# A change to a kernel

A Trainium2 kernel in raw Bass. Each change is traced through the code before it is run; then its result is given, and at the end why.

## The inputs

From the reference program:

~~~python
D_MODEL = 1024
BATCH = 1
SEQ = 2048
DEPTH = 1
CHUNK = 64
ROPE_THETA = 10000.0
EPS = 1e-6
NEG_INF = -1e30
ATT_HEAD_DIM = 64
ATT_WIDTH = D_MODEL // 2
ATT_HEADS = ATT_WIDTH // ATT_HEAD_DIM
ATT_KV_HEADS = ATT_HEADS // 4
ATT_GROUP = ATT_HEADS // ATT_KV_HEADS
KV_WIDTH = ATT_KV_HEADS * ATT_HEAD_DIM
WINDOW = 128
WINDOW_CHUNKS = WINDOW // CHUNK
WIN_KEYS = WINDOW_CHUNKS * CHUNK
HGRN_WIDTH = D_MODEL - ATT_WIDTH
HGRN_EXPAND = 128
HGRN_HEADS = HGRN_WIDTH // HGRN_EXPAND
HGRN_HEAD_K = HGRN_EXPAND
HGRN_HEAD_V = HGRN_WIDTH // HGRN_HEADS
D_MIX = ATT_WIDTH + HGRN_WIDTH
_IN_SIZES = (ATT_WIDTH, KV_WIDTH, KV_WIDTH, ATT_WIDTH,
             HGRN_WIDTH, HGRN_WIDTH, HGRN_WIDTH, HGRN_WIDTH)
P_IN = int(sum(_IN_SIZES))
SPLIT_POINTS = tuple(int(v) for v in np.cumsum(_IN_SIZES)[:-1])
kernel_name = "hybrid_swa_sink_hgrn2_block"
_drawn_inputs = setup_inputs
def setup_inputs(seed: int = 0) -> dict:
    key = jax.random.key(seed)
    ks = jax.random.split(key, 8)
    x = jax.random.normal(ks[0], (BATCH, SEQ, D_MODEL), jnp.float32)
    w_norm_pre = 1.0 + 0.01 * jax.random.normal(ks[1], (DEPTH, D_MODEL), jnp.float32)
    w_in = jax.random.normal(ks[2], (DEPTH, D_MODEL, P_IN), jnp.float32) * D_MODEL ** -0.5
    attn_sinks = 0.5 * jax.random.normal(ks[3], (DEPTH, ATT_HEADS), jnp.float32)
    hgrn_lb = 0.1 * jax.random.normal(ks[4], (DEPTH + 1, HGRN_WIDTH), jnp.float32)
    hgrn_norm = 1.0 + 0.01 * jax.random.normal(ks[5], (DEPTH, HGRN_HEAD_V), jnp.float32)
    w_out = jax.random.normal(ks[6], (DEPTH, D_MIX, D_MODEL), jnp.float32) * D_MIX ** -0.5
    w_norm_post = 1.0 + 0.01 * jax.random.normal(ks[7], (DEPTH, D_MODEL), jnp.float32)
    return {"x": x, "w_norm_pre": w_norm_pre, "w_in": w_in, "attn_sinks": attn_sinks,
            "hgrn_lb": hgrn_lb, "hgrn_norm": hgrn_norm, "w_out": w_out,
            "w_norm_post": w_norm_post}
def setup_inputs(seed=0):
    import zlib
    import numpy as np
    out = dict(_drawn_inputs(seed))
    spreads = {}
    factors = {'w_norm_pre': 3.397, 'attn_sinks': 64.0, 'hgrn_norm': 37.797, 'w_norm_post': 46.243}
    for name, (base, spread) in spreads.items():
        noise = np.random.default_rng([zlib.crc32(name.encode()), seed]).standard_normal(out[name].shape)
        drawn = base * np.exp(spread * noise) if base else spread * noise
        out[name] = __import__('jax').numpy.asarray(drawn.astype(out[name].dtype))
    for name, factor in factors.items():
        out[name] = (out[name] * factor).astype(out[name].dtype)
    return out
~~~

## The kernel

This version passes the check below. Parts that the changes do not touch are left out, as marked.

~~~python
import math
from contextlib import ExitStack
import numpy as np
import concourse.bass as bass
from concourse import mybir
FP32 = mybir.dt.float32
FP32R = mybir.dt.float32r
INT32 = mybir.dt.int32
ALU = mybir.AluOpType
ACT = mybir.ActivationFunctionType
AX = mybir.AxisListType
P = 128
SEQ, D_MODEL = 2048, 1024
N = 512
TILES = SEQ // N
KT = D_MODEL // P
CHUNK = 64
CHUNKS = N // CHUNK
PAIRS = N // P
HEADS = 4
QT = 4
EPS = 1e-6
NEG_INF = -1e30
SCALE = 0.125
ROPE_THETA = 10000.0
K_TILE, V_TILE = 0, 1
# ... lines 27 to 29 left out
WT = OUT0 + KT
ROPE_TILES = [K_TILE] + [Q0 + j for j in range(QT)]
RAW_SLOTS = 4
SPLIT_SLOT = [s for r in (4, 4, 4, 4, 4, 4, 4, 3, 3) for s in range(r)]
# ... lines 34 to 36 left out
XSQ = [s for s in range(PAIR0 + 3, OUT0) if (s - 1 - H0) % 4 != 0][:KT]
MIXA = {SCORES0 + CHUNKS + 3: (0, 1), SCORES0 + CHUNKS + 4: (2, 3)}
H_PARTS = {OUT0 + 1: (0, 1, 2), OUT0 + 2: (3, 4, 5), OUT0 + 3: (6, 7)}
XSUM = 2
def forget(h):
    return H0 + 4 * h
def query(h):
    return H0 + 4 * h + 1
def value(h):
    return H0 + 4 * h + 2
def gate(h):
    return H0 + 4 * h + 3
def before(w, slot):
    return next(v for v in range(w - 1, w - WT - 1, -1) if slot[v % WT] == slot[w])
def split_at(s):
    return [w for w in (s + 2, s + 3) if w - s == (2 if w % WT in (0, 1, 2, 31, 32, 33) else 3)]
def splits(t, s):
    return [t * WT + w for w in split_at(s) if t * WT + w < FRESH]
LATE = 6
FRESH = WT + LATE
DVE_LOW = range(H0 + 8, WT)
FIRST_SPLIT = 2
FIRST_SQUARES = (0, 2, 4, 6, 1, 3)
FIRST_POOL = 3
Y_POOL = (0, 2)
class Count:
    def __init__(self, sem, per_tile):
        self.sem, self.per_tile = sem, per_tile
    def start(self, engine):
        engine.sem_inc(self.sem, self.per_tile)
    def after(self, tile, i):
        assert -self.per_tile <= i < self.per_tile
        return tile * self.per_tile + (self.per_tile + i + 1)
def hybrid_block(nc, x, x_rows, weights, cos, sin, vectors, w_post, squares, out, kept):
    ctx = ExitStack()
    with ctx:
        def sb(name, shape, dt=FP32):
            return ctx.enter_context(nc.sbuf_tensor(name, [P] + shape, dt))
        def sem(name):
            return ctx.enter_context(nc.semaphore(name))
# ... lines 77 to 85 left out
        v_t = sb("v_t", [CHUNK + N])
        cos_t, sin_t = sb("cos_t", [N]), sb("sin_t", [N])
        f_a, f_b, f_c, f_d = (sb(f"f_{c}", [N]) for c in "abcd")
        g_a, g_b = sb("g_a", [N]), sb("g_b", [N])
        q_mid, k_mid = sb("q_mid", [N]), sb("k_mid", [N])
# ... lines 91 to 117 left out
        s_stats = sb("s_stats", [5, 4])
        top, s_max, s_sum, s_inv, sink_d = (s_stats[:, i, :] for i in range(5))
        o_sq, o_scale = v_r, v_r
        o_sq_hi, o_sq_lo = mix_hi[:, KT - 1, :], mix_lo[:, KT - 1, :]
        pair_state = h_mix[:, :].rearrange("p (q n) -> p q n", q=PAIRS)
        y_stats = sb("y_stats", [16])
        y_sq, y_bias, y_scale = y_stats[:, 0:8], y_stats[:, 8:12], y_stats[:, 12:16]
        eps = sb("eps", [1])
        bank = [ctx.enter_context(nc.psum_tensor(f"bank{i}", [P, N], FP32)) for i in range(8)]
        score_b, probs_b, att_b, tok_b, pair_b = bank[3:]
        def acc(w):
            return bank[w % 3]
        y_bank = (score_b, bank[2], bank[0], bank[1]), (probs_b, att_b, tok_b, pair_b)
        x_quarter = [sem(f"x_quarter{k}") for k in range(0, KT, 2)]
        tables_loaded = sem("tables_loaded")
        w_loaded = [sem(f"w_loaded{i}") for i in range(RAW_SLOTS)]
        w_saved = [sem(f"w_saved{i}") for i in range(max(SPLIT_SLOT) + 1)]
        w_ready = [sem(f"w_ready{i}") for i in range(max(SPLIT_SLOT) + 1)]
        swapped = [sem(f"swapped{i}") for i in range(2)]
        res_loaded = sem("res_loaded")
        stored = [sem(f"stored{i}") for i in range(2)]
        def count(name, per_tile):
            return Count(sem(name), per_tile)
        tile_done = count("tile_done", WT - 2)
        x_summed, y_done = count("x_summed", 1), count("y_done", 8)
        scored, turned, weighed = (count(n, CHUNKS) for n in ("scored", "turned", "weighed"))
        k_turned, v_turned, a_done, u_done = (count(n, HEADS) for n in ("k_turned", "v_turned", "a_done", "u_done"))
        o_done, o_summed = count("o_done", HEADS), count("o_summed", HEADS)
        hi_split = count("hi_split", WT)
        gate_ln, gate_sig = (count(n, QT + HEADS) for n in ("gate_ln", "gate_sig"))
        f_ln, f_sig, f_log, f_exp = (count(n, HEADS) for n in ("f_ln", "f_sig", "f_log", "f_exp"))
        p_exp, p_turned = count("p_exp", CHUNKS), count("p_turned", CHUNKS)
        k_ready, v_ready, o_squared, o_rstd = (count(n, HEADS) for n in ("k_ready", "v_ready", "o_squared", "o_rstd"))
        mixa_hi, mixh_hi = count("mixa_hi", QT), count("mixh_hi", HEADS)
        x_squared, h_hi_done = count("x_squared", KT), count("h_hi_done", KT)
        y_squared, x_rstd, y_rstd = count("y_squared", 8), count("x_rstd", 1), count("y_rstd", 4)
        act_step = count("act_step", 2 * (QT + HEADS) + 2 * HEADS + HEADS + 1 + 4)
        tile_read = count("tile_read", OUT0)
        roped = count("roped", len(ROPE_TILES))
        gate_arg = count("gate_arg", QT + HEADS)
        f_gate, f_scan = count("f_gate", HEADS), count("f_scan", HEADS)
        a_masked, state_done, o_gated, head_mixed = (count(n, HEADS) for n in ("a_masked", "state_done", "o_gated", "head_mixed"))
        m_sub, p_inv, gated = (count(n, CHUNKS) for n in ("m_sub", "p_inv", "gated"))
        h_lo_done = count("h_lo_done", KT)
        gate_done = count("gate_done", QT + HEADS)
        f_arg, f_d_scaled = count("f_arg", HEADS), count("f_d_scaled", HEADS)
        y_read, y_biased, finished = count("y_read", 8), count("y_biased", 1), count("finished", 8 - len(Y_POOL))
        dve_step = count("dve_step", 1 + len(ROPE_TILES) + CHUNKS * 4 + 1 + HEADS * 8)
        dve_setup, lb_step = sem("dve_setup"), sem("lb_step")
        act_setup, sum_step, vec_loaded = sem("act_setup"), sem("sum_step"), sem("vec_loaded")
        lo_split = count("lo_split", WT)
        k_mid_done, o_low = count("k_mid_done", HEADS), count("o_low", HEADS)
        p_normed = count("p_normed", CHUNKS)
        mixa_lo, mixh_lo = count("mixa_lo", QT), count("mixh_lo", HEADS)
        x_added = count("x_added", KT - 1)
        y_scaled, finished_pool = count("y_scaled", 2), count("finished_pool", 2)
        pool_sum = sem("pool_sum")
        def loaded(sems, uses, tile, i, n=1):
            return (sems, tile * (16 * n * uses) + 16 * n * (i + 1))
        def wait_raw(engine, i):
            engine.wait_ge(w_loaded[i % RAW_SLOTS], 16 * (i // RAW_SLOTS + 1))
        def uses(slot, start, end):
            return sum(SPLIT_SLOT[i % WT] == slot for i in range(start, end))
        def wait_saved(engine, i):
            slot = SPLIT_SLOT[i % WT]
            engine.wait_ge(w_saved[slot], 32 * uses(slot, LATE, min(i, FRESH)))
        def wait_slot(engine, tile, w):
            v = before(w, SPLIT_SLOT)
            if v % WT in (OUT0 + 3, WT - 1):
                engine.wait_ge(y_done.sem, y_done.after(tile, (3 if v % WT == OUT0 + 3 else 7) - (8 if v < 0 else 0)))
            else:
                place = v % WT - (v % WT > OUT0 + 3)
                engine.wait_ge(tile_done.sem, tile_done.after(tile, place - (tile_done.per_tile if v < 0 else 0)))
        def wait_split(engine, tile, w):
            slot, i = SPLIT_SLOT[w], tile * WT + w
            if i < FRESH:
                engine.wait_ge(lo_split.sem, lo_split.after(tile, w))
            else:
                engine.wait_ge(w_ready[slot], 32 * uses(slot, FRESH, i + 1))
        def chunk(c, n=1):
            return slice(c * CHUNK, (c + n) * CHUNK)
        def by_pair(ap):
            return ap.rearrange("p (q n) -> p q n", q=PAIRS)
        def pair(p):
            return slice(p * P, (p + 1) * P)
        block = ctx.enter_context(nc.Block())
        @block.sync
        def _(sp):
            def load_x(tile, k):
                if k == 0:
                    sp.wait_ge(h_lo_done.sem, h_lo_done.after(tile - 1, -1))
                    sp.wait_ge(x_squared.sem, x_squared.after(tile - 1, -1))
                    sp.wait_ge(finished.sem, finished.after(tile - 2, -1))
                    sp.wait_ge(finished_pool.sem, finished_pool.after(tile - 2, -1))
                sp.dma_start(x_in[:, k:k + 2, :],
                             x[bass.ts(tile, P), k * N:(k + 2) * N].rearrange("p (k n) -> p k n", n=N)).then_inc(x_quarter[k // 2], 16)
            def load_raw(i):
                if i >= RAW_SLOTS:
                    sp.wait_ge(lo_split.sem, lo_split.after(0, 0) + i - RAW_SLOTS)
                w, slot = i % WT, i % RAW_SLOTS
                sp.dma_start(w_raw[:, slot, :, :],
                             weights[w * P:(w + 1) * P, :].rearrange("p (k m) -> p k m", k=KT)).then_inc(w_loaded[slot], 16)
            def save_split(i):
                w, slot = i % WT, SPLIT_SLOT[i % WT]
                sp.wait_ge(lo_split.sem, lo_split.after(0, 0) + i)
                for part, rows in ((w_hi, kept[0]), (w_lo, kept[1])):
                    sp.dma_start(rows[w * P:(w + 1) * P, :].rearrange("p (k m) -> p k m", k=KT),
                                 part[:, slot, :, :].bitcast(FP32)).then_inc(w_saved[slot], 16)
            def load_split(tile, w):
                slot = SPLIT_SLOT[w]
                wait_slot(sp, tile, w)
                wait_saved(sp, tile * WT + w)
                for part, rows in ((w_hi, kept[0]), (w_lo, kept[1])):
                    sp.dma_start(part[:, slot, :, :].bitcast(FP32),
                                 rows[w * P:(w + 1) * P, :].rearrange("p (k m) -> p k m", k=KT)).then_inc(w_ready[slot], 16)
            def load_tables(t):
                sp.wait_ge(roped.sem, roped.after(t - 1, -1))
                sp.dma_start(cos_t[:, :], cos[bass.ts(t, P), :]).then_inc(tables_loaded, 16)
                sp.dma_start(sin_t[:, :], sin[bass.ts(t, P), :]).then_inc(tables_loaded, 16)
            def load_residual(t, half):
                k = half * KT // 2
                if t + 1 < TILES:
                    sp.wait_ge(h_lo_done.sem, h_lo_done.after(t + 1, k + KT // 2 - 1))
                else:
                    sp.wait_ge(h_lo_done.sem, h_lo_done.after(t, -1))
                    sp.wait_ge(x_squared.sem, x_squared.after(t, -1))
                    sp.wait_ge(finished.sem, finished.after(t - 1, -1))
                    sp.wait_ge(finished_pool.sem, finished_pool.after(t - 1, -1))
                sp.dma_start(x_in[:, k:k + KT // 2, :].rearrange("p (b h) n -> p b (h n)", h=2),
                             x_rows[bass.ds(t * N + half * 2 * P, 2 * P), :].rearrange("(b p) f -> p b f", p=P)).then_inc(res_loaded, 16)
# ... lines 248 to 273 left out
        def _(pe):
            for c in (tile_done, x_summed, y_done, scored, turned, weighed, k_turned, v_turned, a_done, u_done, o_done, o_summed):
                c.start(pe)
            def sum_x(tile):
                pe.wait_ge(y_read.sem, y_read.after(tile, -4))
                pe.wait_ge(x_added.sem, x_added.after(tile, KT - 2))
                pe.matmul(probs_b[:, :], ones, x_acc[:, :], start=True, stop=True).then_inc(x_summed.sem, 1)
            def products(w, m, last):
                k, part = m // 3, m % 3
                s = SPLIT_SLOT[w]
                stationary, moving = ((w_hi, h_hi), (w_lo, h_hi), (w_hi, h_lo))[part]
                mm = pe.matmul(acc(w)[:, :], stationary[:, s, k, :], moving[:, k, :],
                               start=(m == 0), stop=(m == 3 * KT - 1), skip_group_check=True)
                if last:
                    mm.then_inc(tile_done.sem, 1)
            def out_product(half, k, b, part):
                w = OUT0 + 4 * half + k // 2
                mix, weight = ((mix_hi, w_hi), (mix_lo, w_hi), (mix_hi, w_lo))[part]
                mm = pe.matmul(y_bank[half][b][:, :], mix[:, k, b * P:(b + 1) * P],
                               weight[:, SPLIT_SLOT[w], (k % 2) * 4:(k % 2) * 4 + 4, :].rearrange("p a m -> p (a m)"),
                               start=(k == 0 and part == 0), stop=(k == KT - 1 and part == 2), skip_group_check=True)
                if k == KT - 1 and part == 2:
                    mm.then_inc(y_done.sem, 1)
                return mm
            def scores(t, c):
                if c == 0:
                    pe.wait_ge(roped.sem, roped.after(t, QT))
                    pe.wait_ge(y_read.sem, y_read.after(t, -1))
                else:
                    pe.wait_ge(m_sub.sem, m_sub.after(t, c - 1))
                for b in range(4):
                    g, hp = b // 2, b % 2
                    mm = pe.matmul(score_b[:, pair(b)], queries[:, hp, c, :, :].rearrange("p j n -> p (j n)"),
                                   k_t[:, g, chunk(c, 2)], start=True, stop=True)
                mm.then_inc(scored.sem, 1)
            def turn(t, c):
                pe.wait_ge(gated.sem, gated.after(t, c - 1))
                pe.transpose(att_b[:, 2 * P:3 * P], v_t[:, chunk(c, 2)], ident)
                pe.wait_ge(p_normed.sem, p_normed.after(t, c))
                for b in range(4):
                    mm = pe.transpose(probs_b[:, pair(b)], probs[:, c % 2, b, :], ident)
                mm.then_inc(turned.sem, 1)
            def weigh(t, c):
                pe.wait_ge(p_turned.sem, p_turned.after(t, c))
                for g in range(2):
                    mm = pe.matmul(att_b[64 * g:64 * g + 64, 0:2 * P], v_tok[:, 64 * g:64 * g + 64],
                                   probs_t[:, 2 * P * g:2 * P * (g + 1)], start=True, stop=True)
                mm.then_inc(weighed.sem, 1)
            def head_turn(t, h):
                pe.wait_ge(k_mid_done.sem, k_mid_done.after(t, h))
                pe.wait_ge(o_rstd.sem, o_rstd.after(t, h - 1))
                for p in range(PAIRS):
                    mm = pe.transpose(tok_b[:, pair(p)], k_mid[:, pair(p)], ident)
                mm.then_inc(k_turned.sem, 1)
                pe.wait_ge(tile_read.sem, tile_read.after(t, value(h)))
                pe.wait_ge(o_gated.sem, o_gated.after(t, h - 1))
                for p in range(PAIRS):
                    mm = pe.transpose(pair_b[:, pair(p)], v_r[:, pair(p)], ident)
                mm.then_inc(v_turned.sem, 1)
            def head_products(t, h):
                pe.wait_ge(v_ready.sem, v_ready.after(t, h))
                for p in range(PAIRS):
                    mm = pe.matmul(pair_b[:, pair(p)], k_mid[:, pair(p)], q_mid[:, pair(p)], start=True, stop=True)
                mm.then_inc(a_done.sem, 1)
                pe.wait_ge(k_ready.sem, k_ready.after(t, h))
                for p in range(PAIRS):
                    mm = pe.matmul(tok_b[:, pair(p)], kv_tok[:, 0, pair(p)], kv_tok[:, 1, pair(p)], start=True, stop=True)
                mm.then_inc(u_done.sem, 1)
            def head_out(t, h):
                pe.wait_ge(a_masked.sem, a_masked.after(t, h))
                pe.wait_ge(state_done.sem, state_done.after(t, h))
                for p in range(PAIRS):
                    pe.matmul(pair_b[:, pair(p)], kv_tok[:, 1, pair(p)], a_t[:, pair(p)],
                              start=True, stop=False, skip_group_check=True)
                    mm = pe.matmul(pair_b[:, pair(p)], read_state[:, p, :], q_mid[:, pair(p)],
                                   start=False, stop=True, skip_group_check=True)
                mm.then_inc(o_done.sem, 1)
            def head_sum(t, h):
                pe.wait_ge(o_low.sem, o_low.after(t, h))
                pe.matmul(tok_b[:, :], ones_r[:, :], o_sq_hi, start=True, stop=False, skip_group_check=True)
                pe.matmul(tok_b[:, :], ones_r[:, :], o_sq_lo, start=False, stop=True,
                          skip_group_check=True).then_inc(o_summed.sem, 1)
# ... lines 356 to 379 left out
            for t in range(TILES):
                for w in range(OUT0):
# ... lines 382 to 384 left out
                    else:
                        pe.wait_ge(tile_read.sem, tile_read.after(t, w - 3))
                    for m in range(3 * KT):
                        if w == 0 and m % 3 == 0:
# ... lines 389 to 394 left out
                for i, (k, b) in enumerate(order):
                    for part in range(3):
# ... lines 397 to 399 left out
                        if part == 0 and k == 0 and b:
                            pe.wait_ge(tile_read.sem, tile_read.after(t, OUT0 - 4 + b))
                        if part == 0 and i % 8 == 0 and k == KT - 2:
                            pe.wait_ge(mixh_lo.sem, mixh_lo.after(t, HEADS - 2))
                        mm = out_product(0, k, b, part)
                    if i % 8 == 7:
                        mm.then_inc(tile_done.sem, 1)
                pe.wait_ge(mixh_lo.sem, mixh_lo.after(t, HEADS - 1))
                for b in range(4):
                    for part in range(3):
                        mm = out_product(0, KT - 1, b, part)
                for w in range(4):
                    wait_split(pe, t, OUT0 + 4 + w)
                    for b in range(4):
                        for k in (2 * w, 2 * w + 1):
                            for part in range(3):
                                mm = out_product(1, k, b, part)
                    if w < 3:
                        mm.then_inc(tile_done.sem, 1)
        @block.scalar
        def _(act):
            for c in (hi_split, gate_ln, gate_sig, f_ln, f_sig, f_log, f_exp, p_exp, p_turned, k_ready, v_ready,
                      o_squared, o_rstd, mixa_hi, mixh_hi, x_squared, h_hi_done, y_squared, x_rstd, y_rstd, act_step):
                c.start(act)
            act.dma_start(vec[:, :], vectors).then_inc(vec_loaded, 16)
            act.preload_act_table_set("natural_log_exp_and_others")
            for i in range(2):
                act.dma_start(sq_in[:, i, :], squares[:, i * P:(i + 1) * P]).then_inc(stored[1], 16)
            links = [0]
            def then(tile, instruction):
                instruction.then_inc(act_step.sem, 1)
                act.wait_ge(act_step.sem, act_step.after(tile, links[0]))
                links[0] += 1
            def split_hi(i):
                tile, w = divmod(i, WT)
                wait_slot(act, tile, w)
                wait_saved(act, i)
                wait_raw(act, i)
                act.activation(w_hi[:, SPLIT_SLOT[w], :, :], w_raw[:, i % RAW_SLOTS, :, :], ACT.Copy).then_inc(hi_split.sem, 1)
            def log1p_exp(tile, src, dst):
                then(tile, act.activation(dst, src, ACT.Abs))
                then(tile, act.activation(dst, dst, ACT.Exp, scale=-1.0))
                return act.activation(dst, dst, ACT.Ln, bias=1.0)
            def gate_first(t, i):
                act.wait_ge(tile_read.sem, tile_read.after(t, Z0 + i if i < QT else gate(i - QT)))
                act.wait_ge(gate_done.sem, gate_done.after(t, i - 1))
                log1p_exp(t, g_b[:, :], g_a[:, :]).then_inc(gate_ln.sem, 1)
            def gate_second(t, i):
                act.wait_ge(gate_arg.sem, gate_arg.after(t, i))
                act.activation(g_a[:, :], g_a[:, :], ACT.Exp).then_inc(gate_sig.sem, 1)
            def exp_scores(t, c):
                act.wait_ge(m_sub.sem, m_sub.after(t, c))
                act.activation(sink_d[:, :], sink_d[:, :], ACT.Exp, scale=SCALE)
                act.activation(probs[:, c % 2, :, :], probs[:, c % 2, :, :], ACT.Exp, scale=SCALE).then_inc(p_exp.sem, 1)
            def rstd(tile, src, dst, width, bias=eps[:, :]):
                then(tile, act.activation(dst, src, ACT.Ln, scale=1.0 / width, bias=bias))
                return act.activation(dst, dst, ACT.Exp, scale=-0.5)
            def square_x(tile, k):
                act.wait_ge(x_quarter[k // 2], 16 * (tile + 1))
                if k:
                    act.wait_ge(x_added.sem, x_added.after(tile, k - 2))
                dst = x_acc if k == 0 else x_sq
                act.activation(dst[:, :], x_in[:, k, :], ACT.Square).then_inc(x_squared.sem, 1)
            def round_h(tile, k):
                act.activation(h_hi[:, k, :], x_in[:, k, :], ACT.Copy, scale=w_pre[:, k:k + 1]).then_inc(h_hi_done.sem, 1)
            def square_y(t, half, b):
                i = 4 * half + b
                act.wait_ge(y_done.sem, y_done.after(t, i))
                act.wait_ge(y_squared.sem, y_squared.after(t, i - 1))
                act.activation(f_c[:, :], y_bank[half][b][:, :], ACT.Square, accum_out=y_sq[:, i:i + 1]).then_inc(y_squared.sem, 1)
            split_hi(0)
            act.wait_ge(vec_loaded, 16)
# ... lines 472 to 478 left out
            for i, k in enumerate(FIRST_SQUARES):
                steps = KT - i if i == len(FIRST_SQUARES) - 1 else 1
                act.activation(q_gate[:, k, :], x_in[:, k, :], ACT.Square).then_inc(x_squared.sem, steps)
            for h in range(2):
                act.dma_start(w_post_t[:, h, :], w_post[:, h * N:(h + 1) * N]).then_inc(stored[0], 16)
            act.wait_ge(dve_setup, 2)
            act.activation(lb_e[:, :], lb_e[:, :], ACT.Exp).then_inc(act_setup, 1)
            for t in range(TILES):
                links[0] = 0
                for s in range(WT):
                    c = s - SCORES0
                    h, kind = divmod(s - 1 - H0, 4) if H0 < s <= OUT0 else (0, None)
                    z = s - 1 - Z0 if 0 <= s - 1 - Z0 < QT else None
                    if s == XSUM:
                        act.wait_ge(x_summed.sem, x_summed.after(t, 0))
                        rstd(t, probs_b[:, :], x_scale[:, :], D_MODEL).then_inc(x_rstd.sem, 1)
                    for k in H_PARTS.get(s, ()) if t + 1 < TILES else ():
                        round_h(t + 1, k)
                    if s == K_TILE + 1:
                        for i in splits(t, s):
                            split_hi(i)
                    if s - 1 in ROPE_TILES:
                        r = ROPE_TILES.index(s - 1)
                        src, dst = ((f_a, f_b), (f_c, f_d))[r % 2]
                        act.wait_ge(tile_read.sem, tile_read.after(t, s - 1))
                        for b in range(4):
                            act.dma_start(dst[32 * b:32 * b + 32, :],
                                          src[32 * (b ^ 1):32 * (b ^ 1) + 32, :]).then_inc(swapped[r % 2], 16)
                    if z is not None:
                        gate_first(t, z)
                    if kind == 0:
                        act.wait_ge(tile_read.sem, tile_read.after(t, forget(h)))
                        log1p_exp(t, f_b[:, :], f_a[:, :]).then_inc(f_ln.sem, 1)
                    if kind == 1:
                        act.wait_ge(f_scan.sem, f_scan.after(t, h))
                        act.activation(f_b[:, :], f_c[:, :], ACT.Exp, scale=-1.0)
                        act.activation(to_mid[:, h % 2, :], g_mid[:, :], ACT.Exp)
                        act.activation(to_end[:, h % 2, :], by_pair(f_c[:, :])[:, :, P - 1], ACT.Exp)
                        act.activation(f_d[:, :], f_c[:, :], ACT.Exp).then_inc(f_exp.sem, 1)
                    if kind == 3:
                        gate_first(t, QT + h)
                    if 1 <= c <= CHUNKS:
                        act.wait_ge(turned.sem, turned.after(t, c - 1))
                        act.activation(v_tok[:, :], att_b[:, 2 * P:3 * P], ACT.Copy)
                        act.activation(probs_t[:, :], probs_b[:, :], ACT.Copy).then_inc(p_turned.sem, 1)
                    if 0 <= c < 3:
                        exp_scores(t, c)
                    if z is not None:
                        gate_second(t, z)
                    if kind == 0:
                        act.wait_ge(f_arg.sem, f_arg.after(t, h))
                        act.activation(f_a[:, :], f_a[:, :], ACT.Exp).then_inc(f_sig.sem, 1)
                    if kind == 3:
                        gate_second(t, QT + h)
                    for head in range(HEADS):
                        if s == gate(head) + 4:
                            act.wait_ge(head_mixed.sem, head_mixed.after(t, head))
                            act.activation(mix_hi[:, QT + head, :], h_mix[:, :], ACT.Copy).then_inc(mixh_hi.sem, 1)
                    for i in splits(t, s) if s != K_TILE + 1 else ():
                        split_hi(i)
                    if 3 <= c < CHUNKS:
                        exp_scores(t, c)
                    if kind == 0:
                        act.wait_ge(f_gate.sem, f_gate.after(t, h))
                        act.activation(f_b[:, :], f_b[:, :], ACT.Ln).then_inc(f_log.sem, 1)
                    for head in range(HEADS):
                        if s == gate(head):
                            act.wait_ge(k_turned.sem, k_turned.after(t, head))
                            act.activation(kv_tok[:, 0, :], tok_b[:, :], ACT.Copy).then_inc(k_ready.sem, 1)
                            act.wait_ge(v_turned.sem, v_turned.after(t, head))
                            act.activation(kv_tok[:, 1, :], pair_b[:, :], ACT.Copy).then_inc(v_ready.sem, 1)
                        if s == gate(head) + 2:
                            act.wait_ge(o_done.sem, o_done.after(t, head))
# ... lines 552 to 556 left out
                    for j in MIXA.get(s, ()):
                        act.wait_ge(gated.sem, gated.after(t, CHUNKS - 1))
                        act.activation(mix_hi[:, j, :], q_gate[:, QT + j, :], ACT.Copy).then_inc(mixa_hi.sem, 1)
                    if s in XSQ and t + 1 < TILES:
                        square_x(t + 1, XSQ.index(s))
                    if s == OUT0 + 4:
                        for b in range(4):
# ... lines 564 to 579 left out
        def _(dve):
            for c in (tile_read, roped, gate_arg, f_gate, f_scan, a_masked, state_done, o_gated,
                      head_mixed, m_sub, p_inv, gated, gate_done, f_arg, f_d_scaled, h_lo_done, y_read, y_biased, finished, dve_step):
                c.start(dve)
            links = [0]
            def then(tile, instruction):
                instruction.then_inc(dve_step.sem, 1)
                dve.wait_ge(dve_step.sem, dve_step.after(tile, links[0]))
                links[0] += 1
            def low_h(tile, k):
                dve.wait_ge(h_hi_done.sem, h_hi_done.after(tile, k))
                dve.scalar_tensor_tensor(h_lo[:, k, :], x_in[:, k, :], w_pre[:, k:k + 1], h_hi[:, k, :],
                                         ALU.mult, ALU.subtract).then_inc(h_lo_done.sem, 1)
            def split_lo(i):
                dve.wait_ge(hi_split.sem, hi_split.after(0, 0) + i)
                if i in (DVE_LOW.start, DVE_LOW.stop):
                    dve.wait_ge(lo_split.sem, lo_split.after(0, 0) + i - 1)
                s = SPLIT_SLOT[i % WT]
                dve.tensor_tensor(w_lo[:, s, :, :], w_raw[:, i % RAW_SLOTS, :, :], w_hi[:, s, :, :], ALU.subtract).then_inc(lo_split.sem, 1)
            dve.memset(ones, 1.0)
# ... lines 600 to 607 left out
            dve.memset(first_mask[:, CHUNK:P], 0.0)
            dve.wait_ge(hi_split.sem, hi_split.after(0, 0))
            dve.tensor_tensor(w_lo[:, 0, :, :], w_raw[:, 0, :, :], w_hi[:, 0, :, :], ALU.subtract).then_inc(lo_split.sem, 1)
            dve.wait_ge(vec_loaded, 16)
# ... lines 612 to 621 left out
            for i, k in enumerate(terms):
                dve.wait_ge(sum_step, len(own) + i)
                if i:
                    dve.wait_ge(x_squared.sem, x_squared.after(0, FIRST_POOL + i - 1))
                dve.tensor_tensor(x_acc[:, :], x_acc[:, :] if i else q_gate[:, own[0], :], q_gate[:, k, :],
                                  ALU.add).then_inc(sum_step, 1)
            dve.wait_ge(sum_step, len(own) + len(terms))
            dve.wait_ge(pool_sum, FIRST_POOL - 1)
            dve.tensor_tensor(x_acc[:, :], x_acc[:, :], x_sq[:, :], ALU.add).then_inc(x_added.sem, x_added.per_tile)
            dve.wait_ge(act_setup, 1)
            dve.tensor_tensor(lb_m[:, :], lb_e[:, 0:HEADS], lb_e[:, HEADS:], ALU.add).then_inc(lb_step, 1)
            dve.wait_ge(lb_step, 2)
            dve.reciprocal(lb_m[:, :], lb_m[:, :]).then_inc(lb_step, 1)
            dve.wait_ge(lb_step, 3)
            dve.tensor_tensor(lb[:, :], lb_e[:, 0:HEADS], lb_m[:, :], ALU.mult).then_inc(lb_step, 1)
            dve.wait_ge(lb_step, 4)
            dve.tensor_scalar(lb_rest[:, :], lb[:, :], -1.0, 1.0, ALU.mult, ALU.add)
            dve.tensor_scalar(sink8[:, :], sink_in, 1.0 / SCALE, None, ALU.mult)
            dve.wait_ge(stored[1], 32)
            def per_chunk(ap):
                return ap.rearrange("p (c n) -> p c n", n=CHUNK)
            def rope_copy(t, r):
                w = ROPE_TILES[r]
                src = (f_a, f_c)[r % 2]
                dve.wait_ge(tile_done.sem, tile_done.after(t, w))
                dve.wait_ge(k_mid_done.sem, k_mid_done.after(t, -1))
                dve.wait_ge(roped.sem, roped.after(t, r - 2))
                dve.tensor_copy(src[:, :], acc(w)[:, :]).then_inc(tile_read.sem, 1)
            def rope_turn(t, r):
                a, b = ((f_a, f_b), (f_c, f_d))[r % 2]
                if r == 0:
                    dve.wait_ge(tables_loaded, t * 32 + 32)
                    dve.tensor_tensor(cos_t[:, :], cos_t[:, :], x_scale[:, :], ALU.mult)
                    then(t, dve.tensor_tensor(sin_t[:, :], sin_t[:, :], x_scale[:, :], ALU.mult))
                dve.wait_ge(*loaded(swapped[r % 2], (3, 2)[r % 2], t, r // 2, 4))
                dve.tensor_tensor(a[:, :], a[:, :], cos_t[:, :], ALU.mult)
                then(t, dve.tensor_tensor(b[:, :], b[:, :], sin_t[:, :], ALU.mult))
                if r == 0:
                    for g in range(2):
                        rows = slice(64 * g, 64 * g + 64)
                        last = dve.tensor_tensor(k_t[rows, g, CHUNK:], a[rows, :], b[rows, :], ALU.add)
                else:
                    dve.wait_ge(stored[0], t * 32 + 32)
                    last = dve.tensor_tensor(queries[:, (r - 1) // 2, :, (r - 1) % 2, :], per_chunk(a[:, :]),
                                             per_chunk(b[:, :]), ALU.add)
                last.then_inc(roped.sem, 1)
            def gate_scale(t, w, i):
                dve.wait_ge(tile_done.sem, tile_done.after(t, w))
                dve.wait_ge(gate_done.sem, gate_done.after(t, i - 1))
                dve.tensor_tensor(g_b[:, :], acc(w)[:, :], x_scale[:, :], ALU.mult).then_inc(tile_read.sem, 1)
            def gate_first(t, i):
                dve.wait_ge(gate_ln.sem, gate_ln.after(t, i))
                dve.scalar_tensor_tensor(g_a[:, :], g_b[:, :], 0.0, g_a[:, :], ALU.min, ALU.subtract).then_inc(gate_arg.sem, 1)
            def gate_second(t, i, dst):
                dve.wait_ge(gate_sig.sem, gate_sig.after(t, i))
                if i < QT:
                    dve.tensor_tensor(dst, g_b[:, :], g_a[:, :], ALU.mult).then_inc(gate_done.sem, 1)
                else:
                    dve.scalar_tensor_tensor(dst, g_b[:, :], w_head, g_a[:, :], ALU.mult, ALU.mult).then_inc(gate_done.sem, 1)
            def mask_head(t, h):
                dve.wait_ge(a_done.sem, a_done.after(t, h))
                dve.tensor_scalar(read_state[:, 0, :], carry[:, h, :], to_mid[:, h % 2, 0:1], None, ALU.mult)
                dve.copy_predicated(by_pair(a_t[:, :]), causal.unsqueeze(1).broadcast_to([P, PAIRS, P]),
                                    by_pair(pair_b[:, :])).then_inc(a_masked.sem, 1)
# ... lines 686 to 699 left out
            def gate_head(t, h):
                dve.wait_ge(gate_done.sem, gate_done.after(t, QT + h))
                dve.wait_ge(o_squared.sem, o_squared.after(t, h))
                dve.tensor_tensor(h_mix[:, :], pair_b[:, :], z_r[:, :], ALU.mult).then_inc(o_gated.sem, 1)
            def mix_head(t, h):
                dve.wait_ge(o_rstd.sem, o_rstd.after(t, h))
                dve.wait_ge(o_gated.sem, o_gated.after(t, h))
                dve.tensor_tensor(h_mix[:, :], h_mix[:, :], o_scale[:, :], ALU.mult).then_inc(head_mixed.sem, 1)
            def softmax_first(t, c):
                pr = probs[:, c % 2, :, :]
                src = score_b[:, :].rearrange("p (b m) -> p b m", b=4)
                dve.wait_ge(scored.sem, scored.after(t, c))
                if c == 0:
                    then(t, dve.tensor_tensor(pr, src, first_mask[:, :].unsqueeze(1).broadcast_to([P, 4, P]), ALU.add))
                    src = pr
                then(t, dve.reduce_max(top[:, :], src, axis=AX.X))
                then(t, dve.tensor_tensor(s_max[:, :], top[:, :], sink8[:, :], ALU.max))
                dve.tensor_tensor(sink_d[:, :], sink8[:, :], s_max[:, :], ALU.subtract)
                dve.tensor_tensor(pr, src, s_max[:, :].unsqueeze(2).broadcast_to([P, 4, P]), ALU.subtract).then_inc(m_sub.sem, 1)
                if c == 0:
                    dve.memset(first_mask[:, 0:CHUNK], 0.0)
            def softmax_sums(t, c):
                dve.wait_ge(p_exp.sem, p_exp.after(t, c))
                dve.wait_ge(p_normed.sem, p_normed.after(t, c - 1))
                then(t, dve.reduce_sum(s_sum[:, :], probs[:, c % 2, :, :], axis=AX.X))
                then(t, dve.tensor_tensor(s_sum[:, :], s_sum[:, :], sink_d[:, :], ALU.add))
                dve.reciprocal(s_inv[:, :], s_sum[:, :]).then_inc(p_inv.sem, 1)
            def copy_y(t, half, b):
                dve.wait_ge(y_squared.sem, y_squared.after(t, 4 * half + b))
                dve.tensor_tensor(q_gate[:, 2 * b + half, :], y_bank[half][b][:, :], w_post_t[:, half, :], ALU.mult).then_inc(y_read.sem, 1)
            for t in range(TILES):
                links[0] = 0
                for s in range(WT):
                    c = s - SCORES0
                    h_of, kind = divmod(s - 1 - H0, 4) if H0 < s <= OUT0 else (0, None)
                    if 0 <= s - 1 - Z0 < QT:
                        gate_scale(t, s - 1, s - 1 - Z0)
                    if kind == 3:
                        gate_scale(t, gate(h_of), QT + h_of)
                    if kind == 0:
                        dve.wait_ge(tile_done.sem, tile_done.after(t, forget(h_of)))
                        dve.wait_ge(k_mid_done.sem, k_mid_done.after(t, h_of - 1))
                        dve.wait_ge(roped.sem, roped.after(t, QT))
                        dve.tensor_tensor(f_b[:, :], acc(forget(h_of))[:, :], x_scale[:, :], ALU.mult).then_inc(tile_read.sem, 1)
                    if s - 1 in ROPE_TILES:
                        rope_copy(t, ROPE_TILES.index(s - 1))
                    if s - 1 == V_TILE:
                        dve.wait_ge(tile_done.sem, tile_done.after(t, V_TILE))
                        dve.wait_ge(x_rstd.sem, x_rstd.after(t, 0))
                        dve.tensor_tensor(v_t[:, CHUNK:], acc(V_TILE)[:, :], x_scale[:, :], ALU.mult).then_inc(tile_read.sem, 1)
                    for h in range(HEADS):
                        if s == gate(h) + 3:
                            gate_head(t, h)
                        if s == gate(h) + 4:
                            mix_head(t, h)
                            if h == HEADS - 1:
                                dve.wait_ge(mixh_hi.sem, mixh_hi.after(t, h))
                                dve.tensor_tensor(mix_lo[:, KT - 1, :], h_mix[:, :], mix_hi[:, KT - 1, :], ALU.subtract).then_inc(mixh_lo.sem, 1)
                    if kind == 2:
                        dve.wait_ge(tile_done.sem, tile_done.after(t, query(h_of)))
                        dve.wait_ge(o_done.sem, o_done.after(t, h_of - 1))
                        dve.wait_ge(f_d_scaled.sem, f_d_scaled.after(t, h_of))
                        dve.tensor_tensor(q_mid[:, :], acc(query(h_of))[:, :], f_d[:, :], ALU.mult).then_inc(tile_read.sem, 1)
                        dve.wait_ge(head_mixed.sem, head_mixed.after(t, h_of - 1))
                        dve.wait_ge(tile_done.sem, tile_done.after(t, value(h_of)))
                        dve.tensor_tensor(v_r[:, :], acc(value(h_of))[:, :], x_scale[:, :], ALU.mult).then_inc(tile_read.sem, 1)
                        then(t, dve.tensor_tensor(to_next[:, :], to_end[:, h_of % 2, 0:PAIRS - 1], to_mid[:, h_of % 2, 1:], ALU.mult))
                    for k in H_PARTS.get(s, ()) if t + 1 < TILES else ():
                        low_h(t + 1, k)
                    if s - 2 in ROPE_TILES:
                        rope_turn(t, ROPE_TILES.index(s - 2))
                    if 0 <= c < CHUNKS:
                        softmax_first(t, c)
                    if 0 <= s - 1 - Z0 < QT:
                        gate_first(t, s - 1 - Z0)
                    if kind == 0:
                        dve.wait_ge(f_ln.sem, f_ln.after(t, h_of))
                        dve.scalar_tensor_tensor(f_a[:, :], f_b[:, :], 0.0, f_a[:, :], ALU.min, ALU.subtract).then_inc(f_arg.sem, 1)
                    if kind == 1:
                        dve.wait_ge(f_exp.sem, f_exp.after(t, h_of))
                        dve.tensor_tensor(f_d[:, :], f_d[:, :], x_scale[:, :], ALU.mult).then_inc(f_d_scaled.sem, 1)
                    if kind == 3:
                        gate_first(t, QT + h_of)
                        mask_head(t, h_of)
                        carry_head(t, h_of)
                    if 0 <= c < 3:
                        softmax_sums(t, c)
                    if 0 <= s - 1 - Z0 < QT:
                        dve.wait_ge(stored[1], t * 48 + 32)
                        gate_second(t, s - 1 - Z0, q_gate[:, s - 1 - Z0 + QT, :])
                    if kind == 0:
                        dve.wait_ge(f_sig.sem, f_sig.after(t, h_of))
                        then(t, dve.tensor_scalar(f_b[:, :], f_a[:, :], lb_rest[:, h_of:h_of + 1], lb[:, h_of:h_of + 1],
                                                  ALU.mult, ALU.add))
                        dve.tensor_scalar(f_a[:, :], f_b[:, :], -1.0, 1.0, ALU.mult, ALU.add).then_inc(f_gate.sem, 1)
                    if kind == 3:
                        gate_second(t, QT + h_of, z_r[:, :])
# ... lines 797 to 808 left out
                    if kind == 0:
                        dve.wait_ge(f_log.sem, f_log.after(t, h_of))
                        then(t, dve.tensor_tensor_scan(f_c[:, :], reset[:, :], f_b[:, :], 0.0, ALU.mult, ALU.add))
                        then(t, dve.tensor_copy(g_mid[:, :], by_pair(f_c[:, :])[:, :, CHUNK - 1]))
                        dve.tensor_tensor(by_pair(f_c[:, :]), by_pair(f_c[:, :]), g_mid[:, :].unsqueeze(2).broadcast_to([P, PAIRS, P]),
                                          ALU.subtract).then_inc(f_scan.sem, 1)
                    for i in splits(t, s):
# ... lines 816 to 832 left out
        def _(pool):
            for c in (lo_split, k_mid_done, o_low, p_normed, mixa_lo, mixh_lo, x_added,
                      y_scaled, finished_pool):
                c.start(pool)
            def split_lo(i):
                pool.wait_ge(hi_split.sem, hi_split.after(0, 0) + i)
                if i in (DVE_LOW.start, DVE_LOW.stop):
                    pool.wait_ge(lo_split.sem, lo_split.after(0, 0) + i - 1)
                s = SPLIT_SLOT[i % WT]
                pool.tensor_tensor(w_lo[:, s, :, :], w_raw[:, i % RAW_SLOTS, :, :], w_hi[:, s, :, :], ALU.subtract).then_inc(lo_split.sem, 1)
            def norm_probs(t, c):
                pr = probs[:, c % 2, :, :]
                pool.wait_ge(p_inv.sem, p_inv.after(t, c))
                pool.tensor_tensor(pr, pr, s_inv[:, :].unsqueeze(2).broadcast_to([P, 4, P]), ALU.mult).then_inc(p_normed.sem, 1)
            def add_x(tile, k):
                pool.wait_ge(x_squared.sem, x_squared.after(tile, k))
                pool.wait_ge(x_added.sem, x_added.after(tile, k - 2))
                pool.tensor_tensor(x_acc[:, :], x_acc[:, :], x_sq[:, :], ALU.add).then_inc(x_added.sem, 1)
# ... lines 851 to 858 left out
            for t in range(TILES):
                for s in range(WT):
# ... lines 861 to 882 left out
                    if kind == 1:
                        pool.wait_ge(f_exp.sem, f_exp.after(t, h_of))
                        pool.wait_ge(a_done.sem, a_done.after(t, h_of - 1))
                        pool.tensor_tensor(k_mid[:, :], f_a[:, :], f_b[:, :], ALU.mult).then_inc(k_mid_done.sem, 1)
                pool.wait_ge(y_read.sem, y_read.after(t, 3))
                pool.wait_ge(res_loaded, t * 32 + 32)
# ... lines 889 to 907 left out
def rope_tables():
    half = 32
    inv = np.float32(ROPE_THETA) ** (-np.arange(half, dtype=np.float32) / np.float32(half))
    angle = inv[:, None] * np.arange(SEQ, dtype=np.float32)[None, :]
    cos, sin = np.cos(angle), np.sin(angle)
    cos, sin = np.concatenate([cos] * 4, axis=0), np.concatenate([-sin, sin, -sin, sin], axis=0)
    tiled = lambda a: np.ascontiguousarray(a.reshape(P, TILES, N).transpose(1, 0, 2).reshape(TILES * P, N), dtype=np.float32)
    return tiled(cos), tiled(sin)
def kernel(x, w_norm_pre, w_in, attn_sinks, hgrn_lb, hgrn_norm, w_out, w_norm_post):
# ... lines 917 to 934 left out
    aps = [nc.dram_tensor(name, a.shape, FP32, kind="ExternalInput").ap() for name, a in arrays.items()]
    out = nc.dram_tensor("out", (SEQ, D_MODEL), FP32, kind="ExternalOutput").ap()
    kept = [nc.dram_tensor(f"kept_{part}", (WT * P, KT * P), FP32, kind="Internal").ap() for part in ("hi", "lo")]
# ... lines 938 to 941 left out
~~~

## The check

Each version is built for the chip and then run in the instruction-level simulator with its race detector on. The run must end, and the outputs must be finite and agree with the reference within bounds. A version can fail by a data race, a semaphore race, a deadlock, NaN or inf, wrong values, a read of memory that it has not written, or a refusal by the build. The simulator fills memory that was never written with NaN and refuses most reads of bytes that still belong to an earlier tile.

## Change 1, to the kernel above

~~~diff
--- before.py
+++ after.py
@@ -133,7 +133,6 @@
         w_loaded = [sem(f"w_loaded{i}") for i in range(RAW_SLOTS)]
         w_saved = [sem(f"w_saved{i}") for i in range(max(SPLIT_SLOT) + 1)]
         w_ready = [sem(f"w_ready{i}") for i in range(max(SPLIT_SLOT) + 1)]
-        swapped = [sem(f"swapped{i}") for i in range(2)]
         res_loaded = sem("res_loaded")
         stored = [sem(f"stored{i}") for i in range(2)]
         def count(name, per_tile):
@@ -143,7 +142,7 @@
         scored, turned, weighed = (count(n, CHUNKS) for n in ("scored", "turned", "weighed"))
         k_turned, v_turned, a_done, u_done = (count(n, HEADS) for n in ("k_turned", "v_turned", "a_done", "u_done"))
         o_done, o_summed = count("o_done", HEADS), count("o_summed", HEADS)
-        hi_split = count("hi_split", WT)
+        hi_split, swapped = count("hi_split", WT), count("swapped", len(ROPE_TILES))
         gate_ln, gate_sig = (count(n, QT + HEADS) for n in ("gate_ln", "gate_sig"))
         f_ln, f_sig, f_log, f_exp = (count(n, HEADS) for n in ("f_ln", "f_sig", "f_log", "f_exp"))
         p_exp, p_turned = count("p_exp", CHUNKS), count("p_turned", CHUNKS)
@@ -418,7 +417,7 @@
                         mm.then_inc(tile_done.sem, 1)
         @block.scalar
         def _(act):
-            for c in (hi_split, gate_ln, gate_sig, f_ln, f_sig, f_log, f_exp, p_exp, p_turned, k_ready, v_ready,
+            for c in (hi_split, swapped, gate_ln, gate_sig, f_ln, f_sig, f_log, f_exp, p_exp, p_turned, k_ready, v_ready,
                       o_squared, o_rstd, mixa_hi, mixh_hi, x_squared, h_hi_done, y_squared, x_rstd, y_rstd, act_step):
                 c.start(act)
             act.dma_start(vec[:, :], vectors).then_inc(vec_loaded, 16)
@@ -499,11 +498,13 @@
                             split_hi(i)
                     if s - 1 in ROPE_TILES:
                         r = ROPE_TILES.index(s - 1)
-                        src, dst = ((f_a, f_b), (f_c, f_d))[r % 2]
-                        act.wait_ge(tile_read.sem, tile_read.after(t, s - 1))
+                        dst = (f_b, f_d)[r % 2]
+                        act.wait_ge(tile_done.sem, tile_done.after(t, s - 1))
+                        act.wait_ge(roped.sem, roped.after(t, r - 2))
+                        act.wait_ge(k_mid_done.sem, k_mid_done.after(t, -1))
                         for b in range(4):
-                            act.dma_start(dst[32 * b:32 * b + 32, :],
-                                          src[32 * (b ^ 1):32 * (b ^ 1) + 32, :]).then_inc(swapped[r % 2], 16)
+                            copy = act.activation(dst[32 * b:32 * b + 32, :], acc(s - 1)[32 * (b ^ 1):32 * (b ^ 1) + 32, :], ACT.Copy)
+                        copy.then_inc(swapped.sem, 1)
                     if z is not None:
                         gate_first(t, z)
                     if kind == 0:
@@ -640,21 +641,16 @@
             dve.wait_ge(stored[1], 32)
             def per_chunk(ap):
                 return ap.rearrange("p (c n) -> p c n", n=CHUNK)
-            def rope_copy(t, r):
-                w = ROPE_TILES[r]
-                src = (f_a, f_c)[r % 2]
-                dve.wait_ge(tile_done.sem, tile_done.after(t, w))
-                dve.wait_ge(k_mid_done.sem, k_mid_done.after(t, -1))
-                dve.wait_ge(roped.sem, roped.after(t, r - 2))
-                dve.tensor_copy(src[:, :], acc(w)[:, :]).then_inc(tile_read.sem, 1)
             def rope_turn(t, r):
                 a, b = ((f_a, f_b), (f_c, f_d))[r % 2]
                 if r == 0:
                     dve.wait_ge(tables_loaded, t * 32 + 32)
+                    dve.wait_ge(x_rstd.sem, x_rstd.after(t, 0))
                     dve.tensor_tensor(cos_t[:, :], cos_t[:, :], x_scale[:, :], ALU.mult)
                     then(t, dve.tensor_tensor(sin_t[:, :], sin_t[:, :], x_scale[:, :], ALU.mult))
-                dve.wait_ge(*loaded(swapped[r % 2], (3, 2)[r % 2], t, r // 2, 4))
-                dve.tensor_tensor(a[:, :], a[:, :], cos_t[:, :], ALU.mult)
+                dve.wait_ge(swapped.sem, swapped.after(t, r))
+                dve.wait_ge(k_mid_done.sem, k_mid_done.after(t, -1))
+                dve.tensor_tensor(a[:, :], acc(ROPE_TILES[r])[:, :], cos_t[:, :], ALU.mult).then_inc(tile_read.sem, 1)
                 then(t, dve.tensor_tensor(b[:, :], b[:, :], sin_t[:, :], ALU.mult))
                 if r == 0:
                     for g in range(2):
@@ -732,6 +728,8 @@
                 for s in range(WT):
                     c = s - SCORES0
                     h_of, kind = divmod(s - 1 - H0, 4) if H0 < s <= OUT0 else (0, None)
+                    if s - 2 in ROPE_TILES:
+                        rope_turn(t, ROPE_TILES.index(s - 2))
                     if 0 <= s - 1 - Z0 < QT:
                         gate_scale(t, s - 1, s - 1 - Z0)
                     if kind == 3:
@@ -741,11 +739,8 @@
                         dve.wait_ge(k_mid_done.sem, k_mid_done.after(t, h_of - 1))
                         dve.wait_ge(roped.sem, roped.after(t, QT))
                         dve.tensor_tensor(f_b[:, :], acc(forget(h_of))[:, :], x_scale[:, :], ALU.mult).then_inc(tile_read.sem, 1)
-                    if s - 1 in ROPE_TILES:
-                        rope_copy(t, ROPE_TILES.index(s - 1))
                     if s - 1 == V_TILE:
                         dve.wait_ge(tile_done.sem, tile_done.after(t, V_TILE))
-                        dve.wait_ge(x_rstd.sem, x_rstd.after(t, 0))
                         dve.tensor_tensor(v_t[:, CHUNK:], acc(V_TILE)[:, :], x_scale[:, :], ALU.mult).then_inc(tile_read.sem, 1)
                     for h in range(HEADS):
                         if s == gate(h) + 3:
@@ -766,8 +761,6 @@
                         then(t, dve.tensor_tensor(to_next[:, :], to_end[:, h_of % 2, 0:PAIRS - 1], to_mid[:, h_of % 2, 1:], ALU.mult))
                     for k in H_PARTS.get(s, ()) if t + 1 < TILES else ():
                         low_h(t + 1, k)
-                    if s - 2 in ROPE_TILES:
-                        rope_turn(t, ROPE_TILES.index(s - 2))
                     if 0 <= c < CHUNKS:
                         softmax_first(t, c)
                     if 0 <= s - 1 - Z0 < QT:
~~~

### Trace

1. The diff, hunk by hunk.
   - The two-element list `swapped` of DMA semaphores goes. `count("swapped", len(ROPE_TILES))` replaces it, 5 per tile.
   - ACT adds `swapped` to its `start` list.
   - ACT slot `s`, tile `s - 1`: four partition-swapping DMAs become four `ACT.Copy` reads of `acc(s - 1)` into `f_b` or `f_d`. The waits are now `tile_done`, `roped`, `k_mid_done`.
   - DVE `rope_copy` goes. `rope_turn` multiplies `acc(ROPE_TILES[r])` by `cos_t` into `a` and increments `tile_read`. It gains waits on `x_rstd`, `swapped`, `k_mid_done`.
   - `rope_turn` moves to the head of slot `s`. The call of `rope_copy` and the `x_rstd` wait at `V_TILE` go.

2. Semaphore values of `swapped`. `start` adds 5. `after(0, 0)` = 0 + 5 + 0 + 1 = 6, met by the start plus one increment. `after(0, 4)` = 10, and `after(3, 4)` = 15 + 10 = 25 = 5 + 20 increments. Only the fourth copy of each group increments. Does that cover the first three? The Trainium skill states that ScalarE's queue is strict FIFO and that an engine-attached update fires on completion. The code also relies on this order for `v_tok` before `p_turned`. The count is exact and has one incrementing engine.

3. Thresholds at the edges. For t = 0, r = 0, `roped.after(0, -2)` = 5 - 2 + 1 = 4, and its start supplies 5. The assert allows -5 to 4, and r - 2 runs from -2 to 2. `k_mid_done.after(0, -1)` = 4, met by Pool's start. Both pass at once for the first tile, as nothing precedes it.

4. Order of `tile_read`, which readers take as "tile w has been read". Tile 0 is now read in DVE slot 2 at the head, and `V_TILE` = 1 later in that slot, so 0 still precedes 1. In general a rope tile w is read at the head of slot w + 2. A non-rope tile w + 1 is read in the same slot, later; a rope tile w + 1 is read in slot w + 3. A non-rope tile before a rope tile is read at least a slot sooner. The last rope tile Q0 + 3 is read in slot Q0 + 5, ahead of any `gate_scale` or forget read of that slot. One increment per tile remains, so the meaning holds.

5. Can the later read deadlock PE? `pe.wait_ge(tile_read.sem, tile_read.after(t, w - 3))` for w = 3 needs tile 0, read in DVE slot 2. That read needs `swapped` from ACT slot 1, hence `tile_done` of 0, and `x_rstd` from ACT slot 2. A middle rope tile u is read in DVE slot u + 2, before DVE waits for tile u + 1. Slot u + 1 needs at most tile u from its ordinary reads. ACT slot u + 1 waits for tile u and `roped` r - 2, produced in DVE slot u for consecutive Q tiles. PE needs u only before tile u + 3. These chains run backwards in time.

6. `x_rstd` deserves its own question: before, tile 4 was the first to need it; now tile 3 does. It needs `sum_x(t)` issued by PE before the wait of w = 3. The call lies in left-out lines (`between` or around line 389), so the place is not seen. What is printed is `XSUM = 2`, the ACT slot that consumes it at its head, while slot s of ACT handles tile s - 1. That places the consumer beside PE's tiles 1 and 2, though it does not prove the placement. The residual risk is a deadlock.

7. PSUM. The Trainium skill says that two engines on one bank and quadrant at once collide, reads against reads included. ACT reads `acc(w)` after `tile_done`, so PE has finished it. DVE reads it only after `swapped.after(t, r)`, so the four ACT reads are over. PE rewrites that bank for w + 3 after `tile_read` of w, which follows both. Concurrent DVE reads of tiles w - 1 or w + 1 use the other residues mod 3. At the tile's end, `out_product` on banks 2, 0, 1 waits for the last reads through `OUT0 - 4 + b`. No pair is left open.

8. `f_b` and `f_d`, now written by ACT rather than by DMA.
   - r = 2, 4: `f_b` was last read by `rope_turn(r - 2)`, whose `roped` increment is on its last instruction; ACT waits for it. r = 3 does the same for `f_d`.
   - r = 0: the last reader of `f_b` is Pool's `k_mid` of head 3, closed by `k_mid_done.after(t, -1)`.
   - r = 1: the last reader of `f_d` is DVE's `q_mid` product of head 3 of t - 1, and it increments `tile_read`. ACT no longer waits for a DVE read of the present tile. However, PE waited for `tile_read.after(t - 1, OUT0 - 1)` at b = 3 in the output products of t - 1, before any `tile_done` of t. The chain DVE, PE, ACT orders it.

9. `f_a` and `f_c`, written by DVE. `f_a` at r = 0 follows Pool's read through the added `k_mid_done` wait. `f_c` at r = 1 follows ACT's `square_y` scratch writes, since `swapped` of tile t comes later in ACT's FIFO. Later, `f_a` and `f_c` have only DVE users until the heads begin, and `roped.after(t, QT)` is kept there.

10. `x_scale`. ACT rewrites it in slot 2 of tile t. DVE's readers in t - 1 end with the `gate_scale` of the last gate tile, which the output products' `tile_read` wait covers. Its new value reaches `cos_t`, `sin_t` through the added wait, and `v_t` through DVE's program order in slot 2, because `rope_turn(t, 0)` stands ahead of the `V_TILE` read. The removed wait is thus replaced.

11. Same-engine dependencies in `rope_turn`. The `cos_t` product is followed by a `then` on the `sin_t` product, whose wait passes when both have finished. The `a` product is followed by the `b` product with `then`, again before the add. The number of `then` calls is 1 + 5 per tile as before, so `dve_step` stays balanced. ACT gains none.

12. Values. `b` receives row group `b ^ 1` of the projection, exactly what the DMAs gave: 0 from 32, 32 from 0, 64 from 96, 96 from 64. `a` is projection times `cos_t`, without an intermediate copy. The scale by `x_scale` is still inside the tables.

13. Operand rules. Each copy spans 32 partitions starting on a quadrant, 512 fp32 in one PSUM bank, into SBUF. ScalarE may read PSUM. The skill does not say whether ScalarE's input and output may start in different quadrants; its VectorE page tracks the two starts separately, which suggests no such rule there. The DVE product has one PSUM input, within the stated limit. Memory does not grow.

14. Moving `rope_turn` ahead in its slot. `k_t[..., CHUNK:]` is written at slot 2, and no printed carry copy lies between the new and old places. `queries` keeps its `stored[0]` wait. Softmax comes after it in both orders.

15. Weighing. No printed line leaves a fault. The riskiest new access is ACT's write of `f_d` at r = 1, closed by PE's `tile_read` wait in the output products. Left open are the unseen place of `sum_x` and the quadrant-shifted ScalarE copy. The forecast is a pass.

Verdict before the run: it passes the check (chance of passing: 83 in 100).

### Result

The version passed the check. It also gave the right result on a Trainium2 chip.

## Why change 1 passed

A near version failed with a data race:

~~~text
PsumBankConflict: PSUM bank conflict (core 0): DVE READ(bank0) and the earlier PE WRITE(bank0) both use PSUM bank 0, partitions 0-31, and nothing orders them: the earlier instruction is PE instruction #88 and engine DVE is only synchronized with PE instructions through #53.
Prior Instruction I-799 :  PE Matmult out=[dt.float32@bank0_set:[[512, 128], [1, 512]]] in=[dt.float32r@h_hi_set+1536:[[4096, 128], [1, 512]], dt.float32r@w_lo_set+3456:[[4096, 128], [1, 128]]] start_tensor_calc=False stop_tensor_calc=False tile_size=(128, 128) tile_position=(0, 0) 
[cut]
~~~

From that version to this one:

~~~diff
--- before.py
+++ after.py
@@ -646,4 +646,5 @@
                 if r == 0:
                     dve.wait_ge(tables_loaded, t * 32 + 32)
+                    dve.wait_ge(x_rstd.sem, x_rstd.after(t, 0))
                     dve.tensor_tensor(cos_t[:, :], cos_t[:, :], x_scale[:, :], ALU.mult)
                     then(t, dve.tensor_tensor(sin_t[:, :], sin_t[:, :], x_scale[:, :], ALU.mult))
@@ -728,4 +729,6 @@
                     c = s - SCORES0
                     h_of, kind = divmod(s - 1 - H0, 4) if H0 < s <= OUT0 else (0, None)
+                    if s - 2 in ROPE_TILES:
+                        rope_turn(t, ROPE_TILES.index(s - 2))
                     if 0 <= s - 1 - Z0 < QT:
                         gate_scale(t, s - 1, s - 1 - Z0)
@@ -739,5 +742,4 @@
                     if s - 1 == V_TILE:
                         dve.wait_ge(tile_done.sem, tile_done.after(t, V_TILE))
-                        dve.wait_ge(x_rstd.sem, x_rstd.after(t, 0))
                         dve.tensor_tensor(v_t[:, CHUNK:], acc(V_TILE)[:, :], x_scale[:, :], ALU.mult).then_inc(tile_read.sem, 1)
                     for h in range(HEADS):
@@ -760,6 +762,4 @@
                     for k in H_PARTS.get(s, ()) if t + 1 < TILES else ():
                         low_h(t + 1, k)
-                    if s - 2 in ROPE_TILES:
-                        rope_turn(t, ROPE_TILES.index(s - 2))
                     if 0 <= c < CHUNKS:
                         softmax_first(t, c)
~~~

The riskiest point is the meaning of `tile_read`. PE starts tile `w` after `tile_read.after(t, w - 3)`, which counts reads and does not name them, so it protects `acc(w)` only if DVE reads the tiles in tile order. That rule comes from the code. This change moves the bank read of a rope tile one slot later, from slot `w + 1` to slot `w + 2`.

The near version kept `rope_turn` late in slot 2, after the `V_TILE` read. The first increment therefore came from tile 1. It met `tile_read.after(0, 0)` = `OUT0` + 1, and PE began tile 3 in bank 0 before DVE had read tile 0 there.

The message fits. The Matmult writes `bank0_set` with `h_hi_set+1536` (k = 3) and `w_lo_set+3456` = 3 × 1024 + 384 (slot 3, k = 3), which is tile 3. The DVE read is likely tile 0's `cos_t` product, since the message does not name it.

The passing version calls `rope_turn` at the head of the slot, so tile 0 is counted before tile 1 and the last Q tile before the next tile. The original kernel had the early `rope_copy` read, so its order was right too. The Trainium skill says that two engines on one bank and quadrant at once raise an error, so the order matters on a chip as well.

The trace in hindsight. The forecast was right. Step 4 decided it: "so 0 still precedes 1", with one increment per tile in tile order, is exactly what the near version broke. Step 7 then tied that count to PE's rewrite of the bank. The counts 6, 10 and 25 for `swapped` and 4 for `roped` and `k_mid_done` recompute. Step 6 rested on a left-out line, the place of `sum_x`; the run ended, so no deadlock arises there. Step 13 left the quadrant-shifted `ACT.Copy` open; the build accepted it and the chip gave the right result, which settles it for this form.

To carry over. When a read that increments a shared per-tile count moves later, check that the reads still occur in the order the waiter assumes, since a count such as `tile_read` only says how many reads are done. Compare the new place with every other read of that count in the same slot.
